# A change to a kernel

A Trainium2 kernel in Tile for eight cores. Each change is traced through the code before it is run; then its result is given, and at the end why.

## The inputs

From the reference program:

~~~python
D_MODEL = 1024
BATCH = 1
SEQ = 1024
DEPTH = 1
D_MIX = D_MODEL
D_SSM = D_MIX // 2
SSM_GROUP = 16
N_SSM_GROUPS = D_SSM // SSM_GROUP
SSM_STATE = 64
N_DIR = 2
D_FOURIER = D_MIX - D_SSM
N_FOURIER_HEADS = 4
FOURIER_HEAD_DIM = D_FOURIER // N_FOURIER_HEADS
D_FF = 2816
CONV_WIDTH = 3
RMS_EPS = 1e-6
DT_MIN = 1e-3
DT_MAX = 1e-1
kernel_name = "hymba_style_s5_fnet_convffn_encoder"
_drawn_inputs = setup_float32
def setup_float32(seed: int = 0) -> dict:
    key = jax.random.key(0)
    ks = jax.random.split(key, 24)
    f32 = jnp.float32
    G, P, H = N_SSM_GROUPS, SSM_STATE, SSM_GROUP
    def nrm(k, shape, scale):
        return jax.random.normal(k, shape, f32) * scale
    x = jax.random.normal(ks[0], (BATCH, SEQ, D_MODEL), f32)
    g_mix = 1.0 + nrm(ks[1], (DEPTH, D_MODEL), 0.02)
    w_in = nrm(ks[2], (DEPTH, D_MODEL, D_MIX), D_MODEL ** -0.5)
    ssm_lam_re = -0.5 * jnp.exp(nrm(ks[3], (DEPTH, N_DIR, G, P), 0.05))
    n_idx = jnp.arange(P, dtype=f32)
    ssm_lam_im = math.pi * n_idx + nrm(ks[4], (DEPTH, N_DIR, G, P), 0.01)
    ssm_log_dt = jax.random.uniform(ks[5], (DEPTH, N_DIR, G), f32,
                                    math.log(DT_MIN), math.log(DT_MAX))
    b_scale = (2.0 * H) ** -0.5
    ssm_b_re = nrm(ks[6], (DEPTH, N_DIR, G, P, H), b_scale)
    ssm_b_im = nrm(ks[7], (DEPTH, N_DIR, G, P, H), b_scale)
    c_scale = P ** -0.5
    ssm_c_re = nrm(ks[8], (DEPTH, N_DIR, G, H, P), c_scale)
    ssm_c_im = nrm(ks[9], (DEPTH, N_DIR, G, H, P), c_scale)
    ssm_d = nrm(ks[10], (DEPTH, D_SSM), 1.0)
    w_glu = nrm(ks[11], (DEPTH, D_SSM, D_SSM), D_SSM ** -0.5)
    b_glu = nrm(ks[12], (DEPTH, D_SSM), 0.02)
    w_fourier = nrm(ks[13], (DEPTH, N_FOURIER_HEADS, FOURIER_HEAD_DIM, FOURIER_HEAD_DIM),
                    FOURIER_HEAD_DIM ** -0.5)
    w_out = nrm(ks[14], (DEPTH, D_MIX, D_MODEL), D_MIX ** -0.5)
    g_ffn = 1.0 + nrm(ks[15], (DEPTH, D_MODEL), 0.02)
    w_up = nrm(ks[16], (DEPTH, D_MODEL, 2 * D_FF), D_MODEL ** -0.5)
    conv_w = nrm(ks[17], (DEPTH, CONV_WIDTH, 2 * D_FF), CONV_WIDTH ** -0.5)
    conv_b = nrm(ks[18], (DEPTH, 2 * D_FF), 0.02)
    w_down = nrm(ks[19], (DEPTH, D_FF, D_MODEL), D_FF ** -0.5)
    g_final = 1.0 + nrm(ks[20], (D_MODEL,), 0.02)
    return {
        "x": x, "g_mix": g_mix, "w_in": w_in,
        "ssm_lam_re": ssm_lam_re, "ssm_lam_im": ssm_lam_im, "ssm_log_dt": ssm_log_dt,
        "ssm_b_re": ssm_b_re, "ssm_b_im": ssm_b_im, "ssm_c_re": ssm_c_re, "ssm_c_im": ssm_c_im,
        "ssm_d": ssm_d, "w_glu": w_glu, "b_glu": b_glu, "w_fourier": w_fourier,
        "w_out": w_out, "g_ffn": g_ffn, "w_up": w_up, "conv_w": conv_w, "conv_b": conv_b,
        "w_down": w_down, "g_final": g_final,
    }
def setup_float32(seed=0):
    import zlib
    import numpy as np
    out = dict(_drawn_inputs(seed))
    spreads = {}
    factors = {'g_mix': 4.707,
     'ssm_lam_re': 8.0,
     'b_glu': 8.0,
     'g_ffn': 4.033,
     'conv_b': 4.046,
     'g_final': 2.95}
    for name, (base, spread) in spreads.items():
        noise = np.random.default_rng([zlib.crc32(name.encode()), seed]).standard_normal(out[name].shape)
        drawn = base * np.exp(spread * noise) if base else spread * noise
        out[name] = __import__('jax').numpy.asarray(drawn.astype(out[name].dtype))
    for name, factor in factors.items():
        out[name] = (out[name] * factor).astype(out[name].dtype)
    return out
def setup_inputs():
    return {k: jnp.asarray(v).astype(jnp.bfloat16) for k, v in setup_float32(0).items()}
~~~

## The kernel

This version passes the check below. Parts that the changes do not touch are left out, as marked.

~~~python
import math
import ml_dtypes
import numpy as np
import concourse.bass as bass
from concourse import mybir
from concourse.libnrt import get_dma_mask_from_physical
from concourse.replica_groups import PhysicalAddress, logical_to_physical_core_id
AF = mybir.ActivationFunctionType
ALU = mybir.AluOpType
BF = mybir.dt.bfloat16
F32 = mybir.dt.float32
ALL = ("core_a", "core_b", "hbm")
GROUPS = [list(range(8))]
TWO_PI = 2.0 * math.pi
NFF = 11
NPRE = 5
NOWN = 4
NDN = 4
EPS = 1e-6
MAGIC = 12582912.0
TURN = 2.0 * math.pi * (1 - 1e-6)
C_ID, C_CC, C_SC, C_IOTA, C_ALT = 0, 128, 256, 384, 512
C_END = 514
def input_shard_spec():
    return {
        "ssm_lam_re": (None, None, ALL, None),
        "ssm_lam_im": (None, None, ALL, None),
        "ssm_log_dt": (None, None, ALL),
        "ssm_b_re": (None, None, ALL, None, None),
        "ssm_b_im": (None, None, ALL, None, None),
        "ssm_c_re": (None, None, ALL, None, None),
        "ssm_c_im": (None, None, ALL, None, None),
        "ssm_d": (None, ALL),
        "w_fourier": (None, ("core_a", "core_b"), None, "hbm"),
    }
# ... lines 36 to 48 left out
    cs = np.concatenate([np.cos(ang), np.sin(ang)], 2) / 32
# ... lines 50 to 54 left out
def _route(arm, rank):
    base = arm.logical - arm.logical % 8
    dst = logical_to_physical_core_id(base + rank)
    return PhysicalAddress.from_phys(dst), get_dma_mask_from_physical(arm.pa.phys, dst)
def kernel(tc, ins, outs):
    nc = tc.nc
    V, S, G, T = nc.vector, nc.scalar, nc.gpsimd, nc.tensor
    out = outs[0]
    c_np, cs_np, ed_np = _constants()
    cst_d = nc.inline_tensor(c_np, "cst")
    cs_d = nc.inline_tensor(cs_np, "cstab")
    ed_d = nc.inline_tensor(ed_np, "edge")
    pid = nc.sync.partition_id()
    x_d = ins["x"]
    with tc.sbuf_pool(name="wp", bufs=1) as wp, tc.psum_pool(name="ps", bufs=8) as pp:
        def ps(shape, dt=F32):
            return pp.tile(shape, dt, tag="b", name="b")
        sp = wp
        def sb(shape, dt, name, pool=None):
            return (pool or sp).tile(shape, dt, name=name, tag=name)
        wup = [sb([128, 2, 1408], BF, f"wup{k}", wp) for k in range(8)]
        wout = sb([128, 8, 1024], BF, "wout", wp)
        wglu = sb([128, 4, 512], BF, "wglu", wp)
        cst = sb([128, C_END], BF, "cst_sb", wp)
        gfin = sb([128, 1024], BF, "gfin", wp)
        vec = sb([128, 96], F32, "vec", wp)
        bgh = sb([128, 4], F32, "bgh", wp)
        xown = sb([128, 1024], BF, "xown", wp)
        xh = sb([128, 1024], BF, "xh", wp)
        hsel = sb([128, 130], BF, "hsel", wp)
        zz = sb([64, 8, 130], BF, "zz", wp)
        yf = sb([64, 8, 130], BF, "yf", wp)
        zP = sb([128, 4, 130], BF, "zP", wp)
        fP = sb([128, 4, 130], BF, "fP", wp)
        hid = sb([128, 128], BF, "hid", wp)
        zg = sb([128, 4, 130], BF, "zg", wp)
        gt = sb([128, 4, 130], BF, "gt", wp)
        ones = sb([128, 128], BF, "ones", wp)
        hT = sb([128, 8, 130], BF, "hT", wp)
        hg = sb([128, 8, 130], BF, "hg", wp)
        hn = sb([128, 8, 130], BF, "hn", wp)
        hp = sb([128, 8, 130], BF, "hp", wp)
        sq = sb([128, 8, 130], BF, "sq", wp)
        mhalf = sb([128, 8], F32, "mhalf", wp)
        dum = sb([128, 2], F32, "dum", wp)
        ident = cst[:, C_ID : C_ID + 128]
        with tc.sbuf_pool(name="fp", bufs=1) as fp:
            sp = fp
            xr = sb([128, 8, 1024], BF, "xr")
            xT = sb([128, 8, 8, 128], BF, "xT")
            ET = mybir.EngineType
# ... lines 106 to 118 left out
                in_=ins["ssm_lam_im"][0].rearrange("d g p -> g d p"),
            )
            S.activation(dum[:, 0:1], dum[:, 1:2], AF.Exp)
            nc.sync.dma_start(out=cst[:], in_=cst_d[:, :])
            win = sb([128, 8, 192], BF, "win")
            w_in = ins["w_in"][0].rearrange("(k p) c -> p k c", p=128)
            wf = sb([128, 64], BF, "wf")
            gmx = sb([128, 8], BF, "gmx")
            G.dma_start(out=wf[:], in_=ins["w_fourier"][0, 0])
            nc.sync.dma_start(out=win[:, :, 64:192], in_=w_in[:, :, bass.ds((pid // 2) * 128 + 512, 128)])
            G.dma_start(out=gmx[:], in_=ins["g_mix"][0].rearrange("(k p) -> p k", p=128))
            bst = sb([128, 2, 4, 16], BF, "bst")
            for ri, nm in enumerate(("ssm_b_re", "ssm_b_im")):
                for d in range(2):
                    G.dma_start(
                        out=bst[64 * d : 64 * d + 64, ri],
                        in_=ins[nm][0, d].rearrange("g p h -> p g h"),
                    )
            cstg = sb([64, 2, 2, 64], BF, "cstg")
            for ri, nm in enumerate(("ssm_c_re", "ssm_c_im")):
                S.dma_start(
                    out=cstg[:, ri], in_=ins[nm][0].rearrange("d g h p -> (g h) d p")
                )
            xv = x_d[0].rearrange("(c j) d -> c j d", j=8)
            for j in range(8):
                nc.sync.dma_start(out=xr[:, j, :], in_=xv[:, j, :])
                if j == 1:
                    nc.sync.dma_start(out=win[:, :, 0:64], in_=w_in[:, :, bass.ds(pid * 64, 64)])
            dcol = sb([128, 4], BF, "dcol")
            dc1 = sb([16, 4], BF, "dc1")
            G.dma_start(out=dc1[:], in_=ins["ssm_d"][0].rearrange("(g h) -> h g", h=16))
            cs = sb([128, 8, 1024], BF, "cs")
            vB = sb([128, 128], BF, "vB")
            half = pid % 2
            cw_rows = ins["conv_w"][0].rearrange("k c -> (k c)")
            cw_rows = cw_rows.rearrange("(q s t p) -> s q t p", s=2, t=11, p=128)
            cb_rows = ins["conv_b"][0].rearrange("(q s t p) -> s q t p", s=2, t=11, p=128)
            bgl = sb([128, 4], BF, "bgl")
            V.memset(xh[:], 0.0)
            V.memset(hsel[:], 0.0)
            small = [
                (bgl[:], ins["b_glu"][0].rearrange("(p m) -> p m", m=4)),
                (hsel[0:2, :].unsqueeze(1), ed_d[:, bass.ds(pid, 1), :]),
                (xh[0:1, :], x_d[0, bass.ds((pid * 128 + 1023) % 1024, 1), :]),
                (xh[1:2, :], x_d[0, bass.ds((pid * 128 + 128) % 1024, 1), :]),
            ]
            for q in range(6):
                small.append((vB[11 * q : 11 * q + 11, :], cw_rows[bass.ds(half, 1), q].rearrange("s t p -> (s t) p")))
            for q in range(2):
                small.append(
                    (vB[66 + 11 * q : 77 + 11 * q, :], cb_rows[bass.ds(half, 1), q].rearrange("s t p -> (s t) p"))
                )
            small.append((vB[88:96, :], ins["g_ffn"][0].rearrange("(t p) -> t p", p=128)))
            def load_small(n):
                for _ in range(n):
                    o, i = small.pop(0)
                    nc.sync.dma_start(out=o, in_=i)
            for h in range(2):
                nc.sync.dma_start(out=cs[:, 4 * h : 4 * h + 4], in_=cs_d[:, 4 * h : 4 * h + 4, :])
                load_small(3)
            nc.sync.dma_start(out=wglu[:], in_=ins["w_glu"][0].rearrange("(p k) c -> p k c", k=4))
            load_small(1)
            wo = ins["w_out"][0].rearrange("(h p k) c -> h p k c", h=2, k=4)
            for h in (1, 0):
                nc.sync.dma_start(out=wout[:, 4 * h : 4 * h + 4], in_=wo[h])
                load_small(3)
            nc.sync.dma_start(out=xown[:], in_=x_d[0, bass.ds(pid * 128, 128), :])
            nc.sync.dma_start(out=gfin[:], in_=ins["g_final"].rearrange("(o d) -> o d", o=1).to_broadcast([128, 1024]))
            wu = ins["w_up"][0].rearrange("(k p) (b s c) -> s k p b c", p=128, b=2, s=2)
            wd = ins["w_down"][0].rearrange("(s t p) c -> s t p c", s=2, p=128)
            def load_up(k):
                for b in range(2):
                    nc.sync.dma_start(
                        out=wup[k][:, b, :], in_=wu[bass.ds(half, 1), k, :, b, :].rearrange("s p c -> (s p) c")
                    )
            for k in range(NPRE):
                load_up(k)
            V.memset(ones[:], 1.0)
            V.memset(zz[:, 0, 0:1], 0.0)
            V.memset(zz[:, 7, 129:130], 0.0)
            V.memset(yf[:, 0, 0:1], 0.0)
            V.memset(yf[:, 7, 129:130], 0.0)
            V.memset(mhalf[:], -0.5)
            X = sb([128, 2, 4, 128], BF, "X")
            V.memset(X[0:64, :, :, 0:1], 0.0)
            V.memset(X[64:128, :, :, 127:128], 0.0)
            bpad = sb([128, 2, 4, 240], BF, "bpad")
            CW = sb([128, 2, 4, 17, 16], BF, "CW")
            V.memset(bpad[:], 0.0)
            V.memset(CW[0:64, :, :, 0:8, :], 0.0)
            V.memset(CW[64:128, :, :, 9:17, :], 0.0)
            NQ = 9
            Wc = sb([128, 8, 192], BF, "Wc")
            ss = sb([128, 8], F32, "ss")
            rinv = sb([128, 8], F32, "rinv")
            utok = gt[:].rearrange("p a b -> p (a b)")[:, 0:512].rearrange("p (g j h) -> p g j h", g=4, j=8)
            pq = sb([128, 8, 128], BF, "pq")
            junk = sq[:].rearrange("p a b -> p (a b)")[:, 0:1024]
            tps, pjs = {}, {}
            def x_transpose(j):
                tps[j] = ps([128, 8, 128], BF)
                for k in range(8):
                    T.transpose(tps[j][:, k, :], xr[:, j, 128 * k : 128 * k + 128], ident)
            def x_square(j):
                S.activation(junk, xr[:, j, :], AF.Square, accum_out=ss[:, j : j + 1])
            def x_evict(j):
                V.tensor_copy(xT[:, j], tps[j][:])
            def rstd(h):
                s_ = slice(4 * h, 4 * h + 4)
                G.tensor_scalar(rinv[:, s_], ss[:, s_], 1.0 / 1024, EPS, ALU.mult, ALU.add)
                G.tensor_tensor(rinv[:, s_], rinv[:, s_], mhalf[:, 0:4], ALU.pow)
            def project(jp):
                pjs[jp] = ps([128, 2, 192])
                for jj in range(2):
                    for k in range(8):
                        T.matmul(
                            pjs[jp][:, jj, :], xT[:, 2 * jp + jj, k, :], Wc[:, k, :], start=k == 0, stop=k == 7
                        )
            def evict_u(jp):
                V.tensor_mul(
                    utok[:, :, 2 * jp : 2 * jp + 2, :].rearrange("c g j h -> c j g h"),
                    pjs[jp][:, :, 0:64].rearrange("c j (g h) -> c j g h", h=16),
                    rinv[:, 2 * jp : 2 * jp + 2].unsqueeze(2).unsqueeze(3).to_broadcast([128, 2, 4, 16]),
                )
            def evict_v(jp):
                for jj in range(2):
                    j = 2 * jp + jj
                    S.activation(pq[:, j, :], pjs[jp][:, jj, 64:192], AF.Identity, scale=rinv[:, j : j + 1])
            V.tensor_copy(
                pst[64:68, :].rearrange("g (d p) -> g d p", d=2),
                ld4[64:68, :].unsqueeze(2).to_broadcast([4, 2, 64]),
            )
            pps = ps([128, 128], BF)
            T.transpose(pps[:], pst[:], ident)
            prm = sb([128, 3, 4], F32, "prm")
            V.tensor_copy(prm[:], pps[:, 0:96].rearrange("p (k c) -> p k c", k=3)[:, :, 0:4])
# ... lines 255 to 260 left out
            den = sb([128, 4], F32, "den")
            V.tensor_mul(ab[:], lam, dt[:].unsqueeze(1).to_broadcast([128, 2, 4]))
            V.tensor_add(den[:], lsq[:, 0], lsq[:, 1])
            qio = cst[:, C_IOTA : C_IOTA + NQ].unsqueeze(2).to_broadcast([128, NQ, 4])
            aq = sb([128, NQ, 4], F32, "aq")
            V.tensor_scalar_mul(ab[:, 1, :], ab[:, 1, :], 1.0 / TWO_PI)
            V.tensor_mul(aq[:], qio, ab[:, 0, :].unsqueeze(1).to_broadcast([128, NQ, 4]))
            eq = sb([128, NQ, 4], F32, "eq")
            S.activation(eq[:], aq[:], AF.Exp)
            th = sb([128, 2, NQ, 4], F32, "th")
            rd = sb([128, 2, NQ, 4], F32, "rd")
            V.tensor_mul(th[:, 1], qio, ab[:, 1, :].unsqueeze(1).to_broadcast([128, NQ, 4]))
            V.reciprocal(den[:], den[:])
            V.tensor_scalar_add(th[:, 0], th[:, 1], 0.25)
            li = sb([128, 2, 4], F32, "li")
            V.tensor_mul(li[:], lam, den[:].unsqueeze(1).to_broadcast([128, 2, 4]))
            V.tensor_scalar(rd[:], th[:], MAGIC, MAGIC, ALU.add, ALU.subtract)
            V.tensor_sub(th[:], th[:], rd[:])
            sc = sb([128, 2, NQ, 4], F32, "sc")
            S.activation(sc[:], th[:], AF.Sin, scale=TURN)
            rot = sb([128, 2, 4, 128], F32, "rot")
            kk = sb([128, 2, 4, 128], F32, "kk")
            cio = cst[:, C_IOTA : C_IOTA + 128].unsqueeze(1).to_broadcast([128, 4, 128])
            V.tensor_mul(rot[:, 1], cio, th[:, 1, 8, :].unsqueeze(2).to_broadcast([128, 4, 128]))
            rdec = sb([128, 4, 128], F32, "rdec")
            G.tensor_copy(rdec[:], eq[:, 8, :].unsqueeze(2).to_broadcast([128, 4, 128]))
            G.memset(rdec[:, :, 0:1], 0.0)
            G.tensor_scalar_add(rot[:, 0], rot[:, 1], 0.25)
            G.tensor_scalar(kk[:, 0], rot[:, 0], MAGIC, MAGIC, ALU.add, ALU.subtract)
            G.tensor_sub(rot[:, 0], rot[:, 0], kk[:, 0])
            ab_ps = ps([128, 128])
            T.matmul(ab_ps[:, 0:64], cst[:, C_CC : C_CC + 128], wf[:], start=True, stop=True)
            T.matmul(ab_ps[:, 64:128], cst[:, C_SC : C_SC + 128], wf[:], start=True, stop=True)
            AB = sb([128, 128], BF, "AB")
            V.tensor_copy(AB[:], ab_ps[:])
            wt_ps = ps([128, 8, 128], BF)
            for k in range(8):
                T.transpose(wt_ps[:, k, :], win[:, k, 64:192], ident)
            WvT = sb([128, 8, 128], BF, "WvT")
            V.tensor_copy(WvT[:], wt_ps[:])
            x_transpose(0)
            x_square(0)
            gm = gmx[:].unsqueeze(2)
            wv_ps = [ps([128, 4, 128]) for _ in range(2)]
            for k in range(8):
                T.matmul(wv_ps[k // 4][:, k % 4, :], WvT[:, k, :], AB[:], start=True, stop=True)
            x_evict(0)
            V.tensor_mul(Wc[:, :, 0:64], win[:, :, 0:64], gm.to_broadcast([128, 8, 64]))
            for h in range(2):
                V.tensor_mul(
                    Wc[:, 4 * h : 4 * h + 4, 64:192], wv_ps[h][:],
                    gm[:, 4 * h : 4 * h + 4].to_broadcast([128, 4, 128]),
                )
            x_transpose(1)
            x_square(1)
            x_evict(1)
            pw = sb([128, 2, NQ, 4], F32, "pw")
            V.tensor_mul(pw[:], sc[:], eq[:].unsqueeze(1).to_broadcast([128, 2, NQ, 4]))
            nn = sb([128, 2, 4], F32, "nn")
            V.tensor_scalar_add(nn[:, 0], pw[:, 0, 1], -1.0)
            V.tensor_copy(nn[:, 1], pw[:, 1, 1])
            pwb = sb([128, 2, 8, 4], F32, "pwb")
            V.tensor_copy(pwb[0:64], pw[0:64, :, 7::-1, :])
            V.tensor_copy(pwb[64:128], pw[64:128, :, 0:8, :])
            x_transpose(2)
            x_square(2)
            x_evict(2)
            project(0)
            q1 = sb([128, 2, 4], F32, "q1")
            q2 = sb([128, 2, 4], F32, "q2")
            V.tensor_mul(q1[:], nn[:], li[:, 0].unsqueeze(1).to_broadcast([128, 2, 4]))
            V.tensor_mul(q2[:], nn[:], li[:, 1].unsqueeze(1).to_broadcast([128, 2, 4]))
            qq = sb([128, 2, 4], F32, "qq")
            V.tensor_add(qq[:, 0], q1[:, 0], q2[:, 1])
            V.tensor_sub(qq[:, 1], q1[:, 1], q2[:, 0])
            x_transpose(3)
            x_square(3)
            x_evict(3)
            b1 = sb([128, 2, 4, 16], F32, "b1")
            b2 = sb([128, 2, 4, 16], F32, "b2")
            BSH = [128, 2, 4, 16]
            V.tensor_mul(b1[:], bst[:], qq[:, 0].unsqueeze(2).unsqueeze(1).to_broadcast(BSH))
            V.tensor_mul(b2[:], bst[:], qq[:, 1].unsqueeze(2).unsqueeze(1).to_broadcast(BSH))
            bb = sb([128, 2, 4, 16], F32, "bb")
            V.tensor_sub(bb[:, 0], b1[:, 0], b2[:, 1])
            V.tensor_add(bb[:, 1], b1[:, 1], b2[:, 0])
            V.tensor_copy(bpad[:, 0, :, 112:128], bb[:, 0])
            V.tensor_scalar_mul(bpad[:, 1, :, 112:128], bb[:, 1], -1.0)
            rstd(0)
            x_transpose(4)
            x_square(4)
            x_evict(4)
            project(1)
            BL = sb([128, 2, 4, 128], BF, "BL")
            m1 = sb([128, 2, 4, 144], BF, "m1")
            m2 = sb([128, 2, 4, 144], BF, "m2")
            SH = [128, 4, 8, 16]
            def bc_b(ri):
                return bb[:, ri].unsqueeze(2).to_broadcast(SH)
            def bc_p(ri):
                return pwb[:, ri].rearrange("p j g -> p g j").unsqueeze(3).to_broadcast(SH)
            def v4(m):
                return m[:, :, 0:128].rearrange("p g (j h) -> p g j h", h=16)
            G.tensor_mul(v4(m2[:, 0]), bc_b(1), bc_p(1))
            G.tensor_mul(v4(m2[:, 1]), bc_b(1), bc_p(0))
            V.tensor_mul(v4(m1[:, 0]), bc_b(0), bc_p(0))
            x_transpose(5)
            x_square(5)
            evict_v(0)
            x_evict(5)
            V.tensor_mul(v4(m1[:, 1]), bc_b(0), bc_p(1))
            evict_u(0)
            V.tensor_scalar(kk[:, 1], rot[:, 1], MAGIC, MAGIC, ALU.add, ALU.subtract)
            x_transpose(6)
            x_square(6)
            x_evict(6)
            V.tensor_sub(rot[:, 1], rot[:, 1], kk[:, 1])
            project(2)
            x_transpose(7)
            x_square(7)
            rstd(1)
            x_evict(7)
            evict_u(1)
            V.tensor_sub(BL[:, 0], m1[:, 0, :, 0:128], m2[:, 0, :, 0:128])
            V.tensor_add(BL[:, 1], m1[:, 1, :, 0:128], m2[:, 1, :, 0:128])
            rt = sb([128, 2, 4, 128], BF, "rt")
            S.activation(rt[:], rot[:], AF.Sin, scale=TURN)
            evict_v(1)
            project(3)
            bt_ps = ps([128, 2, 4, 128], BF)
            for ri in range(2):
                for g in range(4):
                    T.transpose(bt_ps[:, ri, g, :], BL[:, ri, g, :], ident)
            BT = sb([128, 2, 4, 128], BF, "BT")
            S.copy(BT[:], bt_ps[:])
            c_ps = ps([128, 2, 64], BF)
            for ri in range(2):
                T.transpose(
                    c_ps[:, ri, :], cstg[:, ri].rearrange("q d p -> q (d p)"), cst[0:64, C_ID : C_ID + 64]
                )
            cc = sb([128, 2, 4, 16], F32, "cc")
# ... lines 402 to 404 left out
            evict_v(2)
            evict_v(3)
            S.activation(dum[:, 0:1], rt[:, 0, 0, 0:1], AF.Gelu_apprx_tanh)
            u_ps = ps([128, 4, 128], BF)
            for g in range(4):
                T.transpose(u_ps[:, g, :], utok[:, g].rearrange("c j h -> c (j h)"), ident)
            U = sb([128, 4, 128], BF, "U")
            CO = sb([128, 2, 4, 8, 16], BF, "CO")
            SQ = [128, 4, NQ, 16]
            def bc_c(ri):
                return cc[:, ri].unsqueeze(2).to_broadcast(SQ)
            def bc_q(ri):
                return pw[:, ri].rearrange("p q g -> p g q").unsqueeze(3).to_broadcast(SQ)
            def v9(m):
                return m.rearrange("p g (j h) -> p g j h", h=16)
            G.tensor_mul(v9(m2[:, 0]), bc_c(1), bc_q(1))
            G.tensor_mul(v9(m2[:, 1]), bc_c(1), bc_q(0))
            V.tensor_mul(v9(m1[:, 0]), bc_c(0), bc_q(0))
            V.tensor_copy(U[:], u_ps[:])
            V.tensor_mul(v9(m1[:, 1]), bc_c(0), bc_q(1))
            e_ps = [ps([128, 4, 128]) for _ in range(2)]
            E = sb([128, 2, 4, 128], BF, "E")
            for ri in range(2):
                for g in range(4):
                    T.matmul(e_ps[ri][0:64, g, :], BT[:, ri, g, 0:64], U[:, g, :], start=True, stop=True)
                    T.matmul(e_ps[ri][64:128, g, :], BT[:, ri, g, 64:128], U[:, g, ::-1], start=True, stop=True)
                S.copy(E[:, ri], e_ps[ri][:])
            for ri in range(2):
                o = ALU.subtract if ri == 0 else ALU.add
                V.tensor_tensor(CW[0:64, ri, :, 8:17, :], v9(m1[:, ri])[0:64], v9(m2[:, ri])[0:64], o)
                V.tensor_tensor(CW[64:128, ri, :, 8::-1, :], v9(m1[:, ri])[64:128], v9(m2[:, ri])[64:128], o)
            dsl = zP[0:16, 0, 0:128].rearrange("p (j h) -> p j h", h=16)
            G.tensor_scalar_mul(hid[:], ident, 0.5)
            G.tensor_copy(dsl, cst[0:16, C_ID : C_ID + 16].unsqueeze(1).to_broadcast([16, 8, 16]))
            d_ps = ps([128, 4])
            T.matmul(d_ps[:], zP[0:16, 0, 0:128], dc1[:], start=True, stop=True)
            S.copy(dcol[:], d_ps[:])
            dk = zg[:].rearrange("p a b -> p (a b)")[:, 0:512].rearrange("p (g c) -> p g c", g=4)
            cosT, sinT = rt[:, 0], rt[:, 1]
            t1 = [sb([128, 4, 128], BF, f"t1{i}") for i in range(4)]
            G.tensor_mul(t1[3][:], E[:, 1], cosT)
            G.tensor_mul(
                dk, ident.unsqueeze(1).to_broadcast([128, 4, 128]), dcol[:].unsqueeze(2).to_broadcast([128, 4, 128])
            )
            S.copy(CO[0:64], CW[0:64, :, :, 9:17, :])
            S.copy(CO[64:128], CW[64:128, :, :, 0:8, :])
            k_ps = ps([128, 4, 128])
            for g in range(4):
                for n in range(16):
                    j, ri = n // 2, n % 2
                    T.matmul(
                        k_ps[:, g, :],
                        bpad[:, ri, g, 112 - 16 * j : 240 - 16 * j],
                        CW[:, ri, g, 8 - j : 16 - j, :].rearrange("p q h -> p (q h)"),
                        start=n == 0,
                        stop=False,
                    )
                T.matmul(k_ps[:, g, :], ident, dk[:, g, :], start=False, stop=True)
            KM = sb([128, 4, 128], BF, "KM")
            S.copy(KM[:], k_ps[:])
            V.tensor_mul(t1[0][:], E[:, 0], cosT)
            V.tensor_mul(t1[2][:], E[:, 0], sinT)
            V.tensor_mul(t1[1][:], E[:, 1], sinT)
            zin = sb([128, 2, 4, 128], BF, "zin")
            Z = sb([128, 2, 4, 128], BF, "Z")
            def scan(ri):
                V.tensor_tensor_scan(
                    Z[:, ri].rearrange("p g c -> p (g c)"),
                    rdec[:].rearrange("p g c -> p (g c)"),
                    zin[:, ri].rearrange("p g c -> p (g c)"),
                    0.0,
                    ALU.mult,
                    ALU.add,
                )
            w1 = [sb([128, 4, 128], BF, f"t1{i}") for i in range(4)]
# ... lines 480 to 485 left out
            V.tensor_mul(w1[1][:], Z[:, 1], sinT)
            V.tensor_mul(w1[2][:], Z[:, 1], cosT)
            for ri in range(2):
                a, b = w1[2 * ri], w1[2 * ri + 1]
                op = ALU.add if ri == 0 else ALU.subtract
                V.tensor_tensor(X[0:64, ri, :, 1:128], a[0:64, :, 0:127], b[0:64, :, 0:127], op)
                V.tensor_tensor(
                    X[64:128, ri, :, 0:127], a[64:128, :, 126::-1], b[64:128, :, 126::-1], op
                )
            ep = ps([64, 512])
            op_ = ps([64, 512])
            e5 = ps([64, 8])
            for j in range(8):
                T.matmul(ep[:], pq[:, j, 0:64], cs[:, j, 0:512], start=j == 0, stop=j == 7)
                T.matmul(
                    e5[:, 0:1], pq[:, j, 0:64], cst[:, C_ALT + j % 2 : C_ALT + j % 2 + 1], start=j == 0, stop=j == 7
                )
            for j in range(8):
                T.matmul(op_[:], pq[:, j, 64:128], cs[:, j, 512:1024], start=j == 0, stop=j == 7)
            es = hT[0:64].rearrange("p a b -> p (a b)")[:, 0:513]
            os_ = hg[0:64].rearrange("p a b -> p (a b)")[:, 0:513]
            S.copy(es[:, 0:512], ep[:])
            S.copy(es[:, 512:513], e5[:, 0:1])
            S.copy(os_[:, 0:512], op_[:])
            G.memset(os_[:, 512:513], 0.0)
            V.tensor_sub(
                yf[:, 0:4, 1:129],
                es[:, 0:512].rearrange("p (r i) -> p r i", i=128),
                os_[:, 0:512].rearrange("p (r i) -> p r i", i=128),
            )
            for r in range(4):
                hi = 512 - 128 * r
                V.tensor_add(yf[:, 4 + r, 1:129], es[:, hi : hi - 128 : -1], os_[:, hi : hi - 128 : -1])
            V.tensor_copy(yf[:, 1:8, 0:1], yf[:, 0:7, 128:129])
            V.tensor_copy(yf[:, 0:7, 129:130], yf[:, 1:8, 1:2])
            y_ps = ps([128, 4, 128])
            for g in range(4):
                T.matmul(y_ps[:, g, :], U[:, g, :], KM[:, g, :], start=True, stop=False)
                for ri in range(2):
                    T.matmul(
                        y_ps[:, g, :],
                        X[:, ri, g, :],
                        CO[:, ri, g].rearrange("p j h -> p (j h)"),
                        start=False,
                        stop=ri == 1,
                    )
# ... lines 532 to 536 left out
            )
            z_ps = [ps([64, 4, 128]) for _ in range(2)]
            for j in (0, 7, 1, 2, 3, 4, 5, 6):
                T.matmul(
                    z_ps[j // 4][:, j % 4, :], Zt[:, j].rearrange("c g h -> c (g h)"), hid[:], start=True, stop=True
                )
            zo = zz[:, :, 1:129].rearrange("p r (c j) -> p r c j", j=8)
            S.copy(zz[:, 1:8, 0:1], z_ps[1][:, 3, 15:127:16].unsqueeze(2))
            S.copy(zz[:, 0:7, 129:130], z_ps[0][:, 0, 16:128:16].unsqueeze(2))
            V.tensor_copy(zo[:, :, :, 0:4], z_ps[0][:].rearrange("p j (r c) -> p r c j", c=16))
            S.copy(zo[:, :, :, 4:8], z_ps[1][:].rearrange("p j (r c) -> p r c j", c=16))
            man.__exit__(None, None, None)
            vps = ps([128, 96], BF)
            T.transpose(vps[:], vB[0:96, :], cst[0:96, C_ID : C_ID + 96])
            V.tensor_copy(vec[:], vps[:])
            S.mul(bgh[:], bgl[:], 0.5)
            with tc.collective(replica_groups=GROUPS, shared_outs=[fP[:], zP[:]], sems=2) as cc:
                for n, (dst, src) in enumerate(((fP, yf), (zP, zz))):
                    inc = cc.remote_dma_broadcast_einops(
                        dst[:], src[:], remote_sem=cc.sems[n], rearrange="R (P Q) S F -> S (R P) Q F",
                        sizes={"Q": 4},
                    )
                    cc.wait_inc(cc.sems[n], inc.ins.remote_sem_inc() if hasattr(inc, "ins") else inc, acquire=[dst[:]])
            for k in range(NPRE, 8):
                G.tensor_copy(wup[k][0:1, :, 0:1], zz[0:1, 0:2, 1:2])
                load_up(k)
        with tc.sbuf_pool(name="lp", bufs=1, reuse_waits="tile") as lp:
            wdn = []
            def load_dn(t):
                if t >= NDN:
                    G.tensor_copy(wdn[t][0:1, 0:1], hn[0:1, 7, 0:1])
                nc.sync.dma_start(out=wdn[t][:], in_=wd[bass.ds(half, 1), t].rearrange("s p c -> (s p) c"))
            for t in range(NFF):
                wdn.append(sb([128, 1024], BF, f"wdn{t}", lp))
# ... lines 571 to 573 left out
            ga1 = sb([128, 8, 257], F32, "ga1", lp)
            hb = [ps([128, 3, 130]) for _ in range(3)]
            def hps(m):
                return hb[m // 3][:, m % 3, :]
            for m in range(8):
                T.matmul(
                    hps(m), xh[:, 128 * m : 128 * m + 128], hsel[:], start=m % 3 == 0, stop=False,
                    skip_group_check=True,
                )
                T.matmul(
                    hps(m)[:, 1:129], xown[:, 128 * m : 128 * m + 128], ident, start=False, stop=False,
                    skip_group_check=True,
                )
            for k in range(4):
                for m in range(8):
                    T.matmul(
                        hps(m), wout[:, 4 + k, 128 * m : 128 * m + 128], fP[:, k, :], start=False, stop=False,
                        skip_group_check=True,
                    )
            for m in range(4):
                g_ps = ps([128, 130])
                for k in range(4):
                    T.matmul(g_ps[:], wglu[:, k, m:512:4], zP[:, k, :], start=k == 0, stop=k == 3)
                S.activation(gt[:, m, :], g_ps[:], AF.Tanh, bias=bgh[:, m : m + 1], scale=1.0)
                V.scalar_tensor_tensor(zg[:, m], gt[:, m], 1.0, zP[:, m], ALU.add, ALU.mult)
            for m in range(8):
                for k in range(4):
                    T.matmul(
                        hps(m), wout[:, k, 128 * m : 128 * m + 128], zg[:, k, :], start=False, stop=k == 3,
                        skip_group_check=True,
                    )
# ... lines 605 to 632 left out
            def to_peer(cc, dst, src):
                for arm in tc.SwitchCoreId([mybir.EngineType.Pool], n=128):
                    pa, mask = _route(arm, (arm.logical % 8) ^ 1)
                    cc.remote_dma(
                        dst, src, remote_sem=cc.sems[0], pid=pa.pnc, routing_id=pa.rid, dma_engine_mask=mask
                    )
                cc.wait_inc(cc.sems[0], 16, acquire=[dst])
# ... lines 640 to 651 left out
            def up(i, src, own):
# ... lines 653 to 659 left out
                cv = op.tile([128, 2, 128], F32, tag="cv", name="cv", bufs=3)
                ga = op.tile([128, 128], F32, tag="ga", name="ga", bufs=3)
                if own:
                    hh = op.tile([128, 128], BF, name=f"ho{i}")
                else:
                    hh = op.tile([128, 128], BF, tag="hh", name="hh", bufs=4)
# ... lines 666 to 680 left out
            def down(i, hh, o, h, first, last):
                T.matmul(
                    o[:], hh[:], wdn[i][:, 512 * h : 512 * h + 512], start=first, stop=last, skip_group_check=True
                )
            ho, hq = {}, {}
            def down_peer(i):
                for h in range(2):
                    down(i, hq[i], o_ps[2 + h], h, i == 0, i == NFF - 1)
# ... lines 689 to 709 left out
            og0 = op.tile([128, 512], BF, name="og0")
            og1 = op.tile([128, 512], F32, name="og1")
            fs = op.tile([128, 2], F32, name="fs")
            jf = op.tile([128, 512], BF, name="jf")
# ... lines 714 to 728 left out
            ms = op.tile([128, 1], F32, name="ms")
            of1 = op.tile([128, 257], F32, name="of1")
# ... lines 731 to 750 left out
                        def finish_rows(q, a, b):
                            rows = slice(128 * q, 128 * q + 128)
                            nc.sync.dma_start(out=out[0, rows, 512:1024], in_=b[:, 0:256].bitcast(BF))
                            V.tensor_scalar_mul(a, a, b[:, 256:257])
                            nc.sync.dma_start(out=out[0, rows, 0:512], in_=a)
# ... lines 756 to 762 left out
~~~

## The check

Each version is built for the chip and then run in the instruction-level simulator with its race detector on. The run must end, and the outputs must be finite and agree with the reference within bounds. A version can fail by a data race, a semaphore race, a deadlock, NaN or inf, wrong values, a read of memory that it has not written, or a refusal by the build. The simulator fills memory that was never written with NaN and refuses most reads of bytes that still belong to an earlier tile. Tile gives a tile its slot at its first write; tiles of one tag take their slots in the order in which the code first writes them, while other ready work may be reordered; a deadlock over slots is found when the kernel is built.

## Change 1, to the kernel above

~~~diff
--- before.py
+++ after.py
@@ -125,7 +125,6 @@
             wf = sb([128, 64], BF, "wf")
             gmx = sb([128, 8], BF, "gmx")
             G.dma_start(out=wf[:], in_=ins["w_fourier"][0, 0])
-            nc.sync.dma_start(out=win[:, :, 64:192], in_=w_in[:, :, bass.ds((pid // 2) * 128 + 512, 128)])
             G.dma_start(out=gmx[:], in_=ins["g_mix"][0].rearrange("(k p) -> p k", p=128))
             bst = sb([128, 2, 4, 16], BF, "bst")
             for ri, nm in enumerate(("ssm_b_re", "ssm_b_im")):
@@ -143,10 +142,20 @@
             for j in range(8):
                 nc.sync.dma_start(out=xr[:, j, :], in_=xv[:, j, :])
                 if j == 1:
+                    nc.sync.dma_start(out=win[:, :, 64:192], in_=w_in[:, :, bass.ds((pid // 2) * 128 + 512, 128)])
+                if j == 2:
                     nc.sync.dma_start(out=win[:, :, 0:64], in_=w_in[:, :, bass.ds(pid * 64, 64)])
-            dcol = sb([128, 4], BF, "dcol")
             dc1 = sb([16, 4], BF, "dc1")
+            sh = sb([16, 240], BF, "sh")
+            V.memset(sh[:], 0.0)
             G.dma_start(out=dc1[:], in_=ins["ssm_d"][0].rearrange("(g h) -> h g", h=16))
+            dk16 = sb([16, 4, 16], BF, "dk16")
+            G.tensor_copy(sh[:, 112:128], cst[0:16, C_ID : C_ID + 16])
+            G.tensor_scalar_mul(hid[:], ident, 0.5)
+            G.tensor_mul(
+                dk16[:], cst[0:16, C_ID : C_ID + 16].unsqueeze(1).to_broadcast([16, 4, 16]),
+                dc1[:].unsqueeze(2).to_broadcast([16, 4, 16]),
+            )
             cs = sb([128, 8, 1024], BF, "cs")
             vB = sb([128, 128], BF, "vB")
             half = pid % 2
@@ -202,9 +211,8 @@
             X = sb([128, 2, 4, 128], BF, "X")
             V.memset(X[0:64, :, :, 0:1], 0.0)
             V.memset(X[64:128, :, :, 127:128], 0.0)
-            bpad = sb([128, 2, 4, 240], BF, "bpad")
+            bb16 = sb([128, 2, 4, 16], BF, "bb16")
             CW = sb([128, 2, 4, 17, 16], BF, "CW")
-            V.memset(bpad[:], 0.0)
             V.memset(CW[0:64, :, :, 0:8, :], 0.0)
             V.memset(CW[64:128, :, :, 9:17, :], 0.0)
             NQ = 9
@@ -285,9 +293,10 @@
             rdec = sb([128, 4, 128], F32, "rdec")
             G.tensor_copy(rdec[:], eq[:, 8, :].unsqueeze(2).to_broadcast([128, 4, 128]))
             G.memset(rdec[:, :, 0:1], 0.0)
-            G.tensor_scalar_add(rot[:, 0], rot[:, 1], 0.25)
-            G.tensor_scalar(kk[:, 0], rot[:, 0], MAGIC, MAGIC, ALU.add, ALU.subtract)
-            G.tensor_sub(rot[:, 0], rot[:, 0], kk[:, 0])
+            for j in range(2):
+                x_transpose(j)
+                x_square(j)
+                x_evict(j)
             ab_ps = ps([128, 128])
             T.matmul(ab_ps[:, 0:64], cst[:, C_CC : C_CC + 128], wf[:], start=True, stop=True)
             T.matmul(ab_ps[:, 64:128], cst[:, C_SC : C_SC + 128], wf[:], start=True, stop=True)
@@ -298,22 +307,19 @@
                 T.transpose(wt_ps[:, k, :], win[:, k, 64:192], ident)
             WvT = sb([128, 8, 128], BF, "WvT")
             V.tensor_copy(WvT[:], wt_ps[:])
-            x_transpose(0)
-            x_square(0)
             gm = gmx[:].unsqueeze(2)
             wv_ps = [ps([128, 4, 128]) for _ in range(2)]
             for k in range(8):
                 T.matmul(wv_ps[k // 4][:, k % 4, :], WvT[:, k, :], AB[:], start=True, stop=True)
-            x_evict(0)
-            V.tensor_mul(Wc[:, :, 0:64], win[:, :, 0:64], gm.to_broadcast([128, 8, 64]))
+            G.tensor_mul(Wc[:, :, 0:64], win[:, :, 0:64], gm.to_broadcast([128, 8, 64]))
             for h in range(2):
                 V.tensor_mul(
                     Wc[:, 4 * h : 4 * h + 4, 64:192], wv_ps[h][:],
                     gm[:, 4 * h : 4 * h + 4].to_broadcast([128, 4, 128]),
                 )
-            x_transpose(1)
-            x_square(1)
-            x_evict(1)
+            G.tensor_scalar_add(rot[:, 0], rot[:, 1], 0.25)
+            G.tensor_scalar(kk[:, 0], rot[:, 0], MAGIC, MAGIC, ALU.add, ALU.subtract)
+            G.tensor_sub(rot[:, 0], rot[:, 0], kk[:, 0])
             pw = sb([128, 2, NQ, 4], F32, "pw")
             V.tensor_mul(pw[:], sc[:], eq[:].unsqueeze(1).to_broadcast([128, 2, NQ, 4]))
             nn = sb([128, 2, 4], F32, "nn")
@@ -344,16 +350,16 @@
             bb = sb([128, 2, 4, 16], F32, "bb")
             V.tensor_sub(bb[:, 0], b1[:, 0], b2[:, 1])
             V.tensor_add(bb[:, 1], b1[:, 1], b2[:, 0])
-            V.tensor_copy(bpad[:, 0, :, 112:128], bb[:, 0])
-            V.tensor_scalar_mul(bpad[:, 1, :, 112:128], bb[:, 1], -1.0)
+            V.tensor_copy(bb16[:, 0], bb[:, 0])
+            V.tensor_scalar_mul(bb16[:, 1], bb[:, 1], -1.0)
             rstd(0)
             x_transpose(4)
             x_square(4)
             x_evict(4)
             project(1)
             BL = sb([128, 2, 4, 128], BF, "BL")
-            m1 = sb([128, 2, 4, 144], BF, "m1")
-            m2 = sb([128, 2, 4, 144], BF, "m2")
+            m1 = sb([128, 2, 4, 128], BF, "m1")
+            m2 = sb([128, 2, 4, 128], BF, "m2")
             SH = [128, 4, 8, 16]
             def bc_b(ri):
                 return bb[:, ri].unsqueeze(2).to_broadcast(SH)
@@ -411,17 +417,19 @@
             U = sb([128, 4, 128], BF, "U")
             CO = sb([128, 2, 4, 8, 16], BF, "CO")
             SQ = [128, 4, NQ, 16]
+            m1c = sb([128, 2, 4, 144], BF, "m1c")
+            m2c = sb([128, 2, 4, 144], BF, "m2c")
             def bc_c(ri):
                 return cc[:, ri].unsqueeze(2).to_broadcast(SQ)
             def bc_q(ri):
                 return pw[:, ri].rearrange("p q g -> p g q").unsqueeze(3).to_broadcast(SQ)
             def v9(m):
                 return m.rearrange("p g (j h) -> p g j h", h=16)
-            G.tensor_mul(v9(m2[:, 0]), bc_c(1), bc_q(1))
-            G.tensor_mul(v9(m2[:, 1]), bc_c(1), bc_q(0))
-            V.tensor_mul(v9(m1[:, 0]), bc_c(0), bc_q(0))
+            G.tensor_mul(v9(m2c[:, 0]), bc_c(1), bc_q(1))
+            G.tensor_mul(v9(m2c[:, 1]), bc_c(1), bc_q(0))
+            V.tensor_mul(v9(m1c[:, 0]), bc_c(0), bc_q(0))
             V.tensor_copy(U[:], u_ps[:])
-            V.tensor_mul(v9(m1[:, 1]), bc_c(0), bc_q(1))
+            V.tensor_mul(v9(m1c[:, 1]), bc_c(0), bc_q(1))
             e_ps = [ps([128, 4, 128]) for _ in range(2)]
             E = sb([128, 2, 4, 128], BF, "E")
             for ri in range(2):
@@ -431,35 +439,45 @@
                 S.copy(E[:, ri], e_ps[ri][:])
             for ri in range(2):
                 o = ALU.subtract if ri == 0 else ALU.add
-                V.tensor_tensor(CW[0:64, ri, :, 8:17, :], v9(m1[:, ri])[0:64], v9(m2[:, ri])[0:64], o)
-                V.tensor_tensor(CW[64:128, ri, :, 8::-1, :], v9(m1[:, ri])[64:128], v9(m2[:, ri])[64:128], o)
-            dsl = zP[0:16, 0, 0:128].rearrange("p (j h) -> p j h", h=16)
-            G.tensor_scalar_mul(hid[:], ident, 0.5)
-            G.tensor_copy(dsl, cst[0:16, C_ID : C_ID + 16].unsqueeze(1).to_broadcast([16, 8, 16]))
-            d_ps = ps([128, 4])
-            T.matmul(d_ps[:], zP[0:16, 0, 0:128], dc1[:], start=True, stop=True)
-            S.copy(dcol[:], d_ps[:])
-            dk = zg[:].rearrange("p a b -> p (a b)")[:, 0:512].rearrange("p (g c) -> p g c", g=4)
+                V.tensor_tensor(CW[0:64, ri, :, 8:17, :], v9(m1c[:, ri])[0:64], v9(m2c[:, ri])[0:64], o)
+                V.tensor_tensor(CW[64:128, ri, :, 8::-1, :], v9(m1c[:, ri])[64:128], v9(m2c[:, ri])[64:128], o)
             cosT, sinT = rt[:, 0], rt[:, 1]
             t1 = [sb([128, 4, 128], BF, f"t1{i}") for i in range(4)]
             G.tensor_mul(t1[3][:], E[:, 1], cosT)
-            G.tensor_mul(
-                dk, ident.unsqueeze(1).to_broadcast([128, 4, 128]), dcol[:].unsqueeze(2).to_broadcast([128, 4, 128])
-            )
+            ep = ps([64, 512])
+            op_ = ps([64, 512])
+            e5 = ps([64, 8])
+            for j in range(8):
+                T.matmul(ep[:], pq[:, j, 0:64], cs[:, j, 0:512], start=j == 0, stop=j == 7)
+                T.matmul(
+                    e5[:, 0:1], pq[:, j, 0:64], cst[:, C_ALT + j % 2 : C_ALT + j % 2 + 1], start=j == 0, stop=j == 7
+                )
+            for j in range(8):
+                T.matmul(op_[:], pq[:, j, 64:128], cs[:, j, 512:1024], start=j == 0, stop=j == 7)
+            TT = sb([16, 4, 240], BF, "TT")
+            tt_ps = [ps([16, 2, 240]) for _ in range(2)]
+            for g in range(4):
+                tp = tt_ps[g // 2][:, g % 2, :]
+                for ri in range(2):
+                    T.matmul(
+                        tp, bb16[:, ri, g, :], CW[:, ri, g, 1:16, :].rearrange("p q h -> p (q h)"),
+                        start=ri == 0, stop=False,
+                    )
+                T.matmul(tp[:, 112:128], cst[0:16, C_ID : C_ID + 16], dk16[:, g, :], start=False, stop=True)
+            k_ps = ps([128, 4, 128])
+            for j in range(8):
+                a = 16 * (7 - j)
+                T.matmul(k_ps[:], sh[:, a : a + 128], TT[:, :, a : a + 128], start=j == 0, stop=j == 7)
             S.copy(CO[0:64], CW[0:64, :, :, 9:17, :])
             S.copy(CO[64:128], CW[64:128, :, :, 0:8, :])
-            k_ps = ps([128, 4, 128])
-            for g in range(4):
-                for n in range(16):
-                    j, ri = n // 2, n % 2
-                    T.matmul(
-                        k_ps[:, g, :],
-                        bpad[:, ri, g, 112 - 16 * j : 240 - 16 * j],
-                        CW[:, ri, g, 8 - j : 16 - j, :].rearrange("p q h -> p (q h)"),
-                        start=n == 0,
-                        stop=False,
-                    )
-                T.matmul(k_ps[:, g, :], ident, dk[:, g, :], start=False, stop=True)
+            es = hT[0:64].rearrange("p a b -> p (a b)")[:, 0:513]
+            os_ = hg[0:64].rearrange("p a b -> p (a b)")[:, 0:513]
+            S.copy(es[:, 0:512], ep[:])
+            S.copy(es[:, 512:513], e5[:, 0:1])
+            S.copy(TT[:, 0:2], tt_ps[0][:])
+            S.copy(TT[:, 2:4], tt_ps[1][:])
+            S.copy(os_[:, 0:512], op_[:])
+            G.memset(os_[:, 512:513], 0.0)
             KM = sb([128, 4, 128], BF, "KM")
             S.copy(KM[:], k_ps[:])
             V.tensor_mul(t1[0][:], E[:, 0], cosT)
@@ -492,22 +510,6 @@
                 V.tensor_tensor(
                     X[64:128, ri, :, 0:127], a[64:128, :, 126::-1], b[64:128, :, 126::-1], op
                 )
-            ep = ps([64, 512])
-            op_ = ps([64, 512])
-            e5 = ps([64, 8])
-            for j in range(8):
-                T.matmul(ep[:], pq[:, j, 0:64], cs[:, j, 0:512], start=j == 0, stop=j == 7)
-                T.matmul(
-                    e5[:, 0:1], pq[:, j, 0:64], cst[:, C_ALT + j % 2 : C_ALT + j % 2 + 1], start=j == 0, stop=j == 7
-                )
-            for j in range(8):
-                T.matmul(op_[:], pq[:, j, 64:128], cs[:, j, 512:1024], start=j == 0, stop=j == 7)
-            es = hT[0:64].rearrange("p a b -> p (a b)")[:, 0:513]
-            os_ = hg[0:64].rearrange("p a b -> p (a b)")[:, 0:513]
-            S.copy(es[:, 0:512], ep[:])
-            S.copy(es[:, 512:513], e5[:, 0:1])
-            S.copy(os_[:, 0:512], op_[:])
-            G.memset(os_[:, 512:513], 0.0)
             V.tensor_sub(
                 yf[:, 0:4, 1:129],
                 es[:, 0:512].rearrange("p (r i) -> p r i", i=128),
@@ -545,11 +547,11 @@
             S.copy(zz[:, 0:7, 129:130], z_ps[0][:, 0, 16:128:16].unsqueeze(2))
             V.tensor_copy(zo[:, :, :, 0:4], z_ps[0][:].rearrange("p j (r c) -> p r c j", c=16))
             S.copy(zo[:, :, :, 4:8], z_ps[1][:].rearrange("p j (r c) -> p r c j", c=16))
+            S.mul(bgh[:], bgl[:], 0.5)
             man.__exit__(None, None, None)
             vps = ps([128, 96], BF)
             T.transpose(vps[:], vB[0:96, :], cst[0:96, C_ID : C_ID + 96])
             V.tensor_copy(vec[:], vps[:])
-            S.mul(bgh[:], bgl[:], 0.5)
             with tc.collective(replica_groups=GROUPS, shared_outs=[fP[:], zP[:]], sems=2) as cc:
                 for n, (dst, src) in enumerate(((fP, yf), (zP, zz))):
                     inc = cc.remote_dma_broadcast_einops(
~~~

### Trace

1. Diff walk, in order.
- The `win[:, :, 64:192]` load moves into the x loop at `j == 1`, and the `0:64` load moves to `j == 2`.
- `dcol` goes. `sh` [16,240], `dk16` [16,4,16] and an earlier `hid` write arrive.
- `bpad` becomes `bb16` [128,2,4,16].
- `rot`/`kk` half 0 moves later on GpSimd. Transposes, squares and evictions 0 and 1 move earlier. The `Wc[:, :, 0:64]` product goes from Vector to GpSimd.
- `m1`, `m2` shrink to 128 columns. `m1c`, `m2c` take the 144-column work.
- `dsl`, `d_ps`, `dk` go. `ep`, `op_`, `e5` move earlier. `TT` [16,4,240], `tt_ps` (two tiles) and a new `k_ps` loop arrive.
- The copies into `es` and `os_` move earlier, with two copies into `TT` among them.
- `S.mul(bgh...)` moves above `man.__exit__`.

2. The `win` loads. Readers of `win[:, k, 64:192]` are the `wt_ps` transposes, and of `win[:, :, 0:64]` the GpSimd product. Both stand after the x loop in code, so the writer precedes the reader and Tile orders them by the completed DMA. The halves are disjoint and together cover 0:192.

3. `sh` and `dk16`. `V.memset(sh[:], 0.0)` covers all 240 columns, and then `G.tensor_copy(sh[:, 112:128], cst[0:16, ...])` overwrites 16. `cst` is loaded earlier by `nc.sync.dma_start(out=cst[:]...)`, and `dc1` by the GpSimd DMA directly above. `dk16` multiplies [16,4,16] by `dc1[:].unsqueeze(2)` broadcast to the same shape. All operands are in SBUF, legal for GpSimd. `hid` = 0.5·ident has the same value as before, and no printed writer follows it. `ident` is also ready there.

4. The moved transposes. `x_evict(j)` copies `tps[j]` to `xT` for j = 0, 1, and x rows 0 and 1 are loaded. PSUM tiles in code order are tps0, tps1, `ab_ps`, `wt_ps`, wv0, wv1. Each is evicted by a following Vector read, and eight slots hold six. No cycle is visible in this stretch.

5. GpSimd takes `Wc[:, :, 0:64]` from `win` and `gmx`, both SBUF, with no PSUM operand. `wv_ps` products stay on Vector, as the Trainium skill's PSUM page requires, because GpSimd cannot reach PSUM. `rot[:, 0]` still reads `rot[:, 1]` before `V.tensor_sub(rot[:, 1], ...)` in code, and rt's Sin comes after both. Closed.

6. `bb16` and `m1c`. `bb16[:, 0]` and `bb16[:, 1]` are both written after `bb`, with the minus sign on part 1, as `bpad` had. `m1[:, 0, :, 0:128]` now spans its whole last dimension. `v9(m1c[:, 0])` splits 144 = 9·16. Both parts of `m1c` and `m2c` are written before CW's `tensor_tensor` reads them.

7. `tt_ps` arithmetic. Each tile is 2·240·4 = 1920 bytes, within 2048. For g=0: ri=0 start, ri=1 accumulate, then the `dk16` matmul on columns 112:128 accumulates where the bits are set. For g=1 the start clears the bank's bits but not g=0's data, and g=0 is finished by then. g=2, 3 repeat this in the other bank. `CW[:, ri, g, 1:16, :]` is 15·16 = 240 columns. CW's zeroed parts, 0:8 for the lower partitions and 9:17 for the upper, plus the two `tensor_tensor` ranges cover q 0..16. All is written.

8. The `k_ps` algebra. j=0: a=112, `sh[:, 112:240]` places row h at output 0+h, and TT columns 112:240 are q = 8..15. j=3: a=64, the one lies at column 112, so at output 48+h = 16·3+h, with TT from q=5. j=7: a=0, output 112+h, q = 1..8. This equals the old `CW[:, ri, g, 8 - j : 16 - j, :]`. The skip term sits at TT 112:128, so at column 16j of block j: the diagonal. The output is 512 fp32, one bank. The formula is right, provided TT holds its values.

9. Does TT hold them? Writers of `TT` are `S.copy(TT[:, 0:2], tt_ps[0][:])` and `S.copy(TT[:, 2:4], tt_ps[1][:])`. There is no other printed one. The tile is made by `TT = sb([16, 4, 240], BF, "TT")`, a new name and tag in pool `fp`. In the code the order is: the `tt_ps` matmuls; then `T.matmul(k_ps[:], sh[:, a : a + 128], TT[:, :, a : a + 128], ...)` for j = 0..7; then two CO copies; then `es`; and only then the two TT copies. For j=0 the read is `TT[:, :, 112:240]`, with zero writes to TT behind it. The same holds at j=3 and j=7.

10. Could scheduling put the copies first? Tile derives dependencies from the order in which the code accesses a tile. The read comes first, so the later copy is a write after a read: it must wait for the matmuls, not the reverse. No data edge from copy to matmul exists. Tile also gives a slot at the first write, and here the first access is a read of a tile with no slot. Nothing printed memsets TT, and `sh` and `bb16` are separate tiles. The suspicion ends in a read of memory that no instruction has written. How strictly the builder treats such a read is not stated; a refusal or a slot wait at build is conceivable, but the direct description is a read before write.

11. Remaining places. `e_ps` (2), `ep`, `op_`, `e5`, `tt_ps` (2) and `k_ps` are eight tiles for eight slots, and `e_ps` frees after the E copies. The `es` and `os_` copies come before `yf` reads them, and `hT`, `hg` are otherwise used later. `pq` and `cs` are written before the moved matmuls: evict_v(3) is earlier in code. `junk` (`sq`) and `utok` (`gt`) are unchanged. `bgh` reads `bgl`, loaded in `small`, and is a plain Scalar op wherever `man` ends; the opening of `man` is left out.

12. Weighing. Everything else closes. The `k_ps` matmuls read `TT` before its only writers in the code, on every schedule. Even if the read went through, the bytes are NaN fill and KM would carry it onward into `y_ps`, but the unwritten read is met before that. A build-time slot complaint is the less likely alternative. The forecast is failure by a read of unwritten memory.

Verdict before the run: it reads memory that it has not written, or goes out of bounds (chance of passing: 3 in 100).

### Result

The version read memory that it had not written, or went out of bounds.

~~~text
concourse.bass_interp.WorkerFailure: Worker process crashed during simulation: 1 (exit code 1), 2 (exit code 1), 3 (exit code 1), 4 (exit code 1), 5 (exit code 1), 6 (exit code 1), 7 (exit code 1), 8 (exit code 1)
Worker 1 raised RuntimeError: Attempt to read data for sbuf tensor TT_597 (id: 100) accessed memory that's uninitialized
(The other workers' errors are in this exception's `raised`, and on stderr.)
~~~

## Trying a fix

Step 9 found this fault: the message's `TT_597`, an uninitialized sbuf tensor, is the `TT` that the `k_ps` matmuls read ahead of both copies. The repair must put both `TT` copies between the `tt_ps` matmuls and that loop; moving the copies leaves every matmul in place.

~~~diff
--- before.py
+++ after.py
@@ -465,4 +465,6 @@
                     )
                 T.matmul(tp[:, 112:128], cst[0:16, C_ID : C_ID + 16], dk16[:, g, :], start=False, stop=True)
+            S.copy(TT[:, 0:2], tt_ps[0][:])
+            S.copy(TT[:, 2:4], tt_ps[1][:])
             k_ps = ps([128, 4, 128])
             for j in range(8):
@@ -475,6 +477,4 @@
             S.copy(es[:, 0:512], ep[:])
             S.copy(es[:, 512:513], e5[:, 0:1])
-            S.copy(TT[:, 0:2], tt_ps[0][:])
-            S.copy(TT[:, 2:4], tt_ps[1][:])
             S.copy(os_[:, 0:512], op_[:])
             G.memset(os_[:, 512:513], 0.0)
~~~

The two copies fill all 16 × 4 × 240 elements before any `k_ps` matmul reads them, and Tile then orders the matmuls behind the copies. No tile is added, and eight PSUM slots still hold the eight tiles of the stretch. The copies wait only for the `tt_ps` matmuls. What could still fail is a check on reading `tt_ps`, whose last matmul, the one with `stop=True`, writes only 16 of 240 columns, or a numerical fault hidden so far. Both look unlikely. Chance of passing: 87 in 100.

The patched version passed the check.

The run confirms that with both `TT` copies ahead of the `k_ps` loop the check passes; the patched version was not run on a chip. The patch cures the fault and keeps every part of the change, and it gives up only the place of the two copies behind the `CO` and `es` copies. The forecast's doubts about reading `tt_ps` and about hidden wrong values did not come true. The printed code shows no other place to mend.

## Why change 1 failed

Tile takes its dependencies from the order of accesses in the code, so a write that stands after a read waits for it and never supplies it. Before the change the `k_ps` matmuls read `bpad`, `CW` and `dk`, each written earlier in the code.

The result could not be relied on on a chip either: in the failing order the matmuls would multiply whatever bytes `TT`'s place in SBUF held, and `KM` and `y_ps` would carry them onward. The chip case is not run.

The trace in hindsight. The forecast was right. Steps 9 and 10 decided it, and both hold. The recounts hold as well: 2·240·4 = 1920 bytes per `tt_ps` tile, a = 112, 64 and 0 for j = 0, 3 and 7, and `CW` 1:16 as 15·16 = 240. Steps 7 and 8 are borne out by the patched version, which keeps both loops. The result settles step 10's doubt: the build accepted the read, with neither a refusal nor a slot deadlock, and the simulator objected. Step 11 rested its remark on `man` partly on left-out lines.

To carry over. When a change adds a tile or moves accesses to one, check that the write of the bytes that each read needs stands in the code before that read, as here the copy that fills `TT` and the matmuls that read it: Tile orders accesses as written and will not pull a later write ahead of an earlier read.
